# PSUM bank assignment for the split last down-projection tile and the final-norm transposes

A Trainium2 kernel in raw Bass, reviewed for correctness before it was run.

## The reference

~~~python
import math
import jax
import jax.numpy as jnp
from jax import lax
import numpy as np
D_MODEL = 1024
BATCH = 1
SEQ = 512
DEPTH = 2
RMS_EPS = 1e-6
ROPE_THETA = 500000.0
HEAD_DIM = 64
ROPE_DIMS = HEAD_DIM // 4
Q_BLOCK = 128
NEG_INF = -1e30
MLSTM_HEADS = 4
MLSTM_HEAD_DIM = D_MODEL // 2 // MLSTM_HEADS
MLSTM_W = MLSTM_HEADS * MLSTM_HEAD_DIM
MLSTM_CHUNK = 64
CONV_WIDTH = 4
DIFF_HEADS = 4
DIFF_HEAD_DIM = D_MODEL // 2 // DIFF_HEADS // 2
DIFF_W = DIFF_HEADS * 2 * DIFF_HEAD_DIM
NSA_HEADS = D_MODEL // HEAD_DIM
NSA_KV_HEADS = 4
NSA_HEAD_DIM = HEAD_DIM
NSA_Q_W = NSA_HEADS * NSA_HEAD_DIM
NSA_KV_W = NSA_KV_HEADS * NSA_HEAD_DIM
CMP_BLOCK = 32
CMP_STRIDE = 16
CMP_HIDDEN = 256
SEL_BLOCK = 64
N_SEL = 6
N_LOCAL = 2
WINDOW = 256
NSA_Q_BLOCK = 32
FORCE_SCORE = 1e4
FFN_HIDDEN = -(-8 * D_MODEL // (3 * 256)) * 256
EVEN_SPLITS = (2 * MLSTM_W, MLSTM_W, MLSTM_W, MLSTM_HEADS, MLSTM_HEADS, DIFF_W, DIFF_W, DIFF_W)
ODD_SPLITS = (NSA_Q_W,) + (NSA_KV_W,) * 6 + (3 * NSA_HEADS,)
kernel_name = "hybrid_mlstm_diffattn_nsa_swiglu"
def rmsnorm(x, g):
    xf = x.astype(jnp.float32)
    y = xf * lax.rsqrt(jnp.mean(xf * xf, axis=-1, keepdims=True) + RMS_EPS)
    return (y * g.astype(jnp.float32)).astype(x.dtype)
def split_cols(t, sizes):
    return jnp.split(t, np.cumsum(sizes)[:-1].tolist(), axis=-1)
def partial_rope(x, pos):
    half = ROPE_DIMS // 2
    inv_freq = ROPE_THETA ** (-jnp.arange(half, dtype=jnp.float32) / half)
    ang = pos.astype(jnp.float32)[:, None] * inv_freq[None, :]
    cos = jnp.cos(ang)[:, None, :]
    sin = jnp.sin(ang)[:, None, :]
    xr = x[..., :ROPE_DIMS].astype(jnp.float32)
    x1, x2 = xr[..., :half], xr[..., half:]
    rot = jnp.concatenate([x1 * cos - x2 * sin, x2 * cos + x1 * sin], axis=-1)
    return jnp.concatenate([rot.astype(x.dtype), x[..., ROPE_DIMS:]], axis=-1)
def causal_depthwise_conv(x, w):
    c = x.shape[-1]
    return lax.conv_general_dilated(
        x, w[:, None, :].astype(x.dtype), window_strides=(1,),
        padding=[(CONV_WIDTH - 1, 0)], dimension_numbers=("NWC", "WIO", "NWC"),
        feature_group_count=c)
def mlstm_chunkwise(q, k, v, log_i, log_f):
    B, H, S, dk = q.shape
    dv = v.shape[-1]
    L = MLSTM_CHUNK
    nc = S // L
    f32 = jnp.float32
    chunk = lambda t: jnp.moveaxis(t.astype(f32).reshape(B, H, nc, L, *t.shape[3:]), 2, 0)
    qc = chunk(q)
    kc = chunk(k) * (dk ** -0.5)
    vc = chunk(v)
    ic = chunk(log_i)
    bc = jnp.cumsum(chunk(log_f), axis=-1)
    causal = jnp.tril(jnp.ones((L, L), dtype=bool))
    def step(carry, inp):
        C, n, m = carry
        qt, kt, vt, bt, it = inp
        logw = jnp.where(causal, bt[..., :, None] - bt[..., None, :] + it[..., None, :], -jnp.inf)
        inter = bt + m[..., None]
        m_t = jnp.maximum(inter, jnp.max(logw, axis=-1))
        w_intra = jnp.exp(logw - m_t[..., None])
        w_inter = jnp.exp(inter - m_t)
        s = jnp.einsum('bhtd,bhsd->bhts', qt, kt) * w_intra
        num = jnp.einsum('bhts,bhsv->bhtv', s, vt) + w_inter[..., None] * jnp.einsum('bhvd,bhtd->bhtv', C, qt)
        den = jnp.sum(s, axis=-1) + w_inter * jnp.einsum('bhd,bhtd->bht', n, qt)
        h = num / jnp.maximum(jnp.abs(den), jnp.exp(-m_t))[..., None]
        b_last = bt[..., -1]
        g = b_last[..., None] - bt + it
        m_new = jnp.maximum(b_last + m, jnp.max(g, axis=-1))
        wk = jnp.exp(g - m_new[..., None])
        decay = jnp.exp(b_last + m - m_new)
        C_new = decay[..., None, None] * C + jnp.einsum('bhs,bhsv,bhsd->bhvd', wk, vt, kt)
        n_new = decay[..., None] * n + jnp.einsum('bhs,bhsd->bhd', wk, kt)
        return (C_new, n_new, m_new), h
    init = (jnp.zeros((B, H, dv, dk), f32), jnp.zeros((B, H, dk), f32), jnp.zeros((B, H), f32))
    _, hs = lax.scan(step, init, (qc, kc, vc, bc, ic))
    return hs.transpose(1, 0, 3, 2, 4).reshape(B, S, H, dv)
def diff_attention(q, k, v, lam):
    B, S, H, _, dk = q.shape
    nq = S // Q_BLOCK
    qb = jnp.moveaxis(q.reshape(B, nq, Q_BLOCK, H, 2, dk), 1, 0)
    kpos = jnp.arange(S)
    scale = dk ** -0.5
    def block(args):
        qi, start = args
        s = jnp.einsum('bqhjd,bkhjd->bhjqk', qi, k).astype(jnp.float32) * scale
        qpos = start + jnp.arange(Q_BLOCK)
        s = jnp.where(kpos[None, :] <= qpos[:, None], s, -jnp.inf)
        p = jax.nn.softmax(s, axis=-1)
        a = p[:, :, 0] - lam * p[:, :, 1]
        return jnp.einsum('bhqk,bkhv->bqhv', a.astype(v.dtype), v)
    out = lax.map(block, (qb, jnp.arange(nq) * Q_BLOCK))
    return jnp.moveaxis(out, 0, 1).reshape(B, S, H, v.shape[-1])
def mlstm_diff_mixer(y, pos, layer_idx, w_in, conv_w, b_igate, b_fgate, mlstm_norm,
                     lam_q1, lam_k1, lam_q2, lam_k2, diff_norm, w_out):
    B, S, _ = y.shape
    qk_m, v_m, o_m, i_pre, f_pre, q_d, k_d, v_d = split_cols(y @ w_in, EVEN_SPLITS)
    qk_m = jax.nn.silu(causal_depthwise_conv(qk_m, conv_w))
    q_m, k_m = jnp.split(qk_m, 2, axis=-1)
    heads = lambda t: t.reshape(B, S, MLSTM_HEADS, MLSTM_HEAD_DIM).transpose(0, 2, 1, 3)
    log_i = (i_pre + b_igate).astype(jnp.float32).transpose(0, 2, 1)
    log_f = jax.nn.log_sigmoid((f_pre + b_fgate).astype(jnp.float32)).transpose(0, 2, 1)
    h_m = mlstm_chunkwise(heads(q_m), heads(k_m), heads(v_m), log_i, log_f)
    h_m = rmsnorm(h_m, mlstm_norm).astype(y.dtype) * jax.nn.sigmoid(o_m).reshape(B, S, MLSTM_HEADS, MLSTM_HEAD_DIM)
    qd = partial_rope(q_d.reshape(B, S, 2 * DIFF_HEADS, DIFF_HEAD_DIM), pos).reshape(B, S, DIFF_HEADS, 2, DIFF_HEAD_DIM)
    kd = partial_rope(k_d.reshape(B, S, 2 * DIFF_HEADS, DIFF_HEAD_DIM), pos).reshape(B, S, DIFF_HEADS, 2, DIFF_HEAD_DIM)
    vd = v_d.reshape(B, S, DIFF_HEADS, 2 * DIFF_HEAD_DIM)
    lam_init = 0.8 - 0.6 * math.exp(-0.3 * layer_idx)
    lam = (jnp.exp(jnp.sum(lam_q1.astype(jnp.float32) * lam_k1.astype(jnp.float32)))
           - jnp.exp(jnp.sum(lam_q2.astype(jnp.float32) * lam_k2.astype(jnp.float32))) + lam_init)
    o_d = diff_attention(qd, kd, vd, lam)
    o_d = rmsnorm(o_d, diff_norm) * (1.0 - lam_init)
    mixed = jnp.concatenate([h_m.reshape(B, S, MLSTM_W), o_d.reshape(B, S, DIFF_W)], axis=-1)
    return mixed @ w_out
def compress_blocks(kv, pos_emb, w1, w2):
    B, S, G, d = kv.shape
    r = CMP_BLOCK // CMP_STRIDE
    n_chunks = S // CMP_STRIDE
    n_cmp = n_chunks - r + 1
    ch = kv.reshape(B, n_chunks, CMP_STRIDE, G, d)
    blocks = jnp.concatenate([ch[:, j:j + n_cmp] for j in range(r)], axis=2)
    blocks = blocks + pos_emb[None, None, :, None, :]
    flat = blocks.transpose(0, 1, 3, 2, 4).reshape(B, n_cmp, G, CMP_BLOCK * d)
    return jax.nn.silu(flat @ w1) @ w2
def selection_cover(seq):
    r = CMP_BLOCK // CMP_STRIDE
    n_cmp = seq // CMP_STRIDE - r + 1
    n_blk = seq // SEL_BLOCK
    cs = np.arange(n_cmp) * CMP_STRIDE
    bs = np.arange(n_blk) * SEL_BLOCK
    inter = np.minimum(cs[:, None] + CMP_BLOCK, bs[None, :] + SEL_BLOCK) - np.maximum(cs[:, None], bs[None, :])
    return jnp.asarray(np.clip(inter, 0, None) / CMP_BLOCK, dtype=jnp.float32)
def nsa_mixer(y, pos, w_in, cmp_pos_k, cmp_w1_k, cmp_w2_k, cmp_pos_v, cmp_w1_v, cmp_w2_v, b_gate, w_out):
    B, S, _ = y.shape
    G, HPG, d = NSA_KV_HEADS, NSA_HEADS // NSA_KV_HEADS, NSA_HEAD_DIM
    scale = d ** -0.5
    q, k_c, v_c, k_s, v_s, k_w, v_w, gate_pre = split_cols(y @ w_in, ODD_SPLITS)
    kvh = lambda t: t.reshape(B, S, G, d)
    q = q.reshape(B, S, NSA_HEADS, d)
    q_rot = partial_rope(q, pos)
    kc = compress_blocks(kvh(k_c), cmp_pos_k, cmp_w1_k, cmp_w2_k)
    vc = compress_blocks(kvh(v_c), cmp_pos_v, cmp_w1_v, cmp_w2_v)
    n_cmp = kc.shape[1]
    cmp_end = jnp.arange(n_cmp) * CMP_STRIDE + (CMP_BLOCK - 1)
    n_blk = S // SEL_BLOCK
    n_sel = min(N_SEL, n_blk)
    cover = selection_cover(S)
    k_blocks = partial_rope(kvh(k_s), pos).reshape(B, n_blk, SEL_BLOCK, G, d).transpose(0, 3, 1, 2, 4)
    v_blocks = kvh(v_s).reshape(B, n_blk, SEL_BLOCK, G, d).transpose(0, 3, 1, 2, 4)
    pad = ((0, 0), (WINDOW, 0), (0, 0), (0, 0))
    kw_pad = jnp.pad(partial_rope(kvh(k_w), pos), pad)
    vw_pad = jnp.pad(kvh(v_w), pad)
    gates = jax.nn.sigmoid(gate_pre.reshape(B, S, NSA_HEADS, 3) + b_gate).reshape(B, S, G, HPG, 3)
    bi = jnp.arange(B)[:, None, None, None]
    gi = jnp.arange(G)[None, :, None, None]
    jb = jnp.arange(n_blk)
    nq = S // NSA_Q_BLOCK
    Qb = NSA_Q_BLOCK
    to_blocks = lambda t: jnp.moveaxis(t.reshape(B, nq, Qb, G, HPG, t.shape[-1]), 1, 0)
    def block(args):
        qp, qr, g, start = args
        qpos = start + jnp.arange(Qb)
        s_c = jnp.einsum('bqghd,bngd->bghqn', qp, kc).astype(jnp.float32) * scale
        vis_c = cmp_end[None, :] <= qpos[:, None]
        p_c = jax.nn.softmax(jnp.where(vis_c, s_c, NEG_INF), axis=-1) * vis_c
        o_c = jnp.einsum('bghqn,bngd->bqghd', p_c.astype(vc.dtype), vc)
        imp = jnp.einsum('bghqn,nj->bgqj', p_c, cover)
        rel = (qpos // SEL_BLOCK)[:, None] - jb[None, :]
        forced = (jb[None, :] == 0) | ((rel >= 0) & (rel < N_LOCAL))
        score = jnp.where(rel >= 0, jnp.where(forced, FORCE_SCORE, imp), -1.0)
        _, idx = lax.top_k(score, n_sel)
        k_g = k_blocks[bi, gi, idx].reshape(B, G, Qb, n_sel * SEL_BLOCK, d)
        v_g = v_blocks[bi, gi, idx].reshape(B, G, Qb, n_sel * SEL_BLOCK, d)
        kp = (idx[..., None] * SEL_BLOCK + jnp.arange(SEL_BLOCK)).reshape(B, G, Qb, n_sel * SEL_BLOCK)
        mask_s = (kp <= qpos[None, None, :, None])[:, :, None]
        s_s = jnp.einsum('bqghd,bgqmd->bghqm', qr, k_g).astype(jnp.float32) * scale
        p_s = jax.nn.softmax(jnp.where(mask_s, s_s, NEG_INF), axis=-1)
        o_s = jnp.einsum('bghqm,bgqmd->bqghd', p_s.astype(v_g.dtype), v_g)
        kwin = lax.dynamic_slice_in_dim(kw_pad, start, WINDOW + Qb, axis=1)
        vwin = lax.dynamic_slice_in_dim(vw_pad, start, WINDOW + Qb, axis=1)
        kp_w = start - WINDOW + jnp.arange(WINDOW + Qb)
        dist = qpos[:, None] - kp_w[None, :]
        mask_w = (dist >= 0) & (dist < WINDOW) & (kp_w[None, :] >= 0)
        s_w = jnp.einsum('bqghd,bkgd->bghqk', qr, kwin).astype(jnp.float32) * scale
        p_w = jax.nn.softmax(jnp.where(mask_w, s_w, NEG_INF), axis=-1)
        o_w = jnp.einsum('bghqk,bkgd->bqghd', p_w.astype(vwin.dtype), vwin)
        return g[..., 0:1] * o_c + g[..., 1:2] * o_s + g[..., 2:3] * o_w
    out = lax.map(block, (to_blocks(q), to_blocks(q_rot), to_blocks(gates), jnp.arange(nq) * Qb))
    return jnp.moveaxis(out, 0, 1).reshape(B, S, NSA_Q_W) @ w_out
def swiglu_ffn(h, norm_g, w_gate, w_up, w_down):
    y = rmsnorm(h, norm_g)
    return (jax.nn.silu(y @ w_gate) * (y @ w_up)) @ w_down
def setup_inputs(seed: int = 0) -> dict:
    key = jax.random.key(seed)
    keys = iter(jax.random.split(key, 64))
    nrm = lambda shape, s: jax.random.normal(next(keys), shape, jnp.float32) * s
    gain = lambda shape: 1.0 + nrm(shape, 0.02)
    D = D_MODEL
    p0 = sum(EVEN_SPLITS)
    p1 = sum(ODD_SPLITS)
    d = NSA_HEAD_DIM
    return {
        "x": nrm((BATCH, SEQ, D), 1.0),
        "l0_mix_norm": gain((D,)),
        "l0_w_in": nrm((D, p0), D ** -0.5),
        "l0_conv_w": nrm((CONV_WIDTH, 2 * MLSTM_W), CONV_WIDTH ** -0.5),
        "l0_b_igate": nrm((MLSTM_HEADS,), 0.1),
        "l0_b_fgate": 3.0 + nrm((MLSTM_HEADS,), 0.5),
        "l0_mlstm_norm": gain((MLSTM_HEADS, MLSTM_HEAD_DIM)),
        "l0_lam_q1": nrm((DIFF_HEAD_DIM,), 0.1),
        "l0_lam_k1": nrm((DIFF_HEAD_DIM,), 0.1),
        "l0_lam_q2": nrm((DIFF_HEAD_DIM,), 0.1),
        "l0_lam_k2": nrm((DIFF_HEAD_DIM,), 0.1),
        "l0_diff_norm": gain((DIFF_HEADS, 2 * DIFF_HEAD_DIM)),
        "l0_w_out": nrm((MLSTM_W + DIFF_W, D), (MLSTM_W + DIFF_W) ** -0.5),
        "l0_ffn_norm": gain((D,)),
        "l0_w_gate": nrm((D, FFN_HIDDEN), D ** -0.5),
        "l0_w_up": nrm((D, FFN_HIDDEN), D ** -0.5),
        "l0_w_down": nrm((FFN_HIDDEN, D), FFN_HIDDEN ** -0.5),
        "l1_mix_norm": gain((D,)),
        "l1_w_in": nrm((D, p1), D ** -0.5),
        "l1_cmp_pos_k": nrm((CMP_BLOCK, d), 0.02),
        "l1_cmp_w1_k": nrm((CMP_BLOCK * d, CMP_HIDDEN), (CMP_BLOCK * d) ** -0.5),
        "l1_cmp_w2_k": nrm((CMP_HIDDEN, d), CMP_HIDDEN ** -0.5),
        "l1_cmp_pos_v": nrm((CMP_BLOCK, d), 0.02),
        "l1_cmp_w1_v": nrm((CMP_BLOCK * d, CMP_HIDDEN), (CMP_BLOCK * d) ** -0.5),
        "l1_cmp_w2_v": nrm((CMP_HIDDEN, d), CMP_HIDDEN ** -0.5),
        "l1_b_gate": nrm((NSA_HEADS, 3), 0.1),
        "l1_w_out": nrm((NSA_Q_W, D), NSA_Q_W ** -0.5),
        "l1_ffn_norm": gain((D,)),
        "l1_w_gate": nrm((D, FFN_HIDDEN), D ** -0.5),
        "l1_w_up": nrm((D, FFN_HIDDEN), D ** -0.5),
        "l1_w_down": nrm((FFN_HIDDEN, D), FFN_HIDDEN ** -0.5),
        "final_norm": gain((D,)),
    }
def reference(x, l0_mix_norm, l0_w_in, l0_conv_w, l0_b_igate, l0_b_fgate, l0_mlstm_norm,
              l0_lam_q1, l0_lam_k1, l0_lam_q2, l0_lam_k2, l0_diff_norm, l0_w_out,
              l0_ffn_norm, l0_w_gate, l0_w_up, l0_w_down,
              l1_mix_norm, l1_w_in, l1_cmp_pos_k, l1_cmp_w1_k, l1_cmp_w2_k,
              l1_cmp_pos_v, l1_cmp_w1_v, l1_cmp_w2_v, l1_b_gate, l1_w_out,
              l1_ffn_norm, l1_w_gate, l1_w_up, l1_w_down, final_norm):
    pos = jnp.arange(x.shape[1], dtype=jnp.int32)
    mix_norms = (l0_mix_norm, l1_mix_norm)
    mix_params = (
        (l0_w_in, l0_conv_w, l0_b_igate, l0_b_fgate, l0_mlstm_norm,
         l0_lam_q1, l0_lam_k1, l0_lam_q2, l0_lam_k2, l0_diff_norm, l0_w_out),
        (l1_w_in, l1_cmp_pos_k, l1_cmp_w1_k, l1_cmp_w2_k,
         l1_cmp_pos_v, l1_cmp_w1_v, l1_cmp_w2_v, l1_b_gate, l1_w_out),
    )
    ffn_params = (
        (l0_ffn_norm, l0_w_gate, l0_w_up, l0_w_down),
        (l1_ffn_norm, l1_w_gate, l1_w_up, l1_w_down),
    )
    h = x
    for layer in range(DEPTH):
        y = rmsnorm(h, mix_norms[layer])
        if layer % 2 == 0:
            h = h + mlstm_diff_mixer(y, pos, layer, *mix_params[layer])
        else:
            h = h + nsa_mixer(y, pos, *mix_params[layer])
        h = h + swiglu_ffn(h, *ffn_params[layer])
    return rmsnorm(h, final_norm)
_drawn_inputs = setup_inputs
def setup_inputs(seed=0):
    import zlib
    import numpy as np
    out = dict(_drawn_inputs(seed))
    spreads = {}
    factors = {'l0_b_igate': 64.0,
     'l0_mlstm_norm': 7.226,
     'l0_lam_k1': 97.92,
     'l0_lam_q2': 6.933,
     'l0_lam_k2': 8.0,
     'l0_diff_norm': 4.838,
     'l0_ffn_norm': 3.962,
     'l1_mix_norm': 8.0,
     'l1_cmp_pos_k': 8.0,
     'l1_cmp_pos_v': 63.36,
     'l1_b_gate': 5.958,
     'l1_ffn_norm': 14.546,
     'final_norm': 24.435,
     'l0_lam_q1': 12.935}
    for name, (base, spread) in spreads.items():
        noise = np.random.default_rng([zlib.crc32(name.encode()), seed]).standard_normal(out[name].shape)
        drawn = base * np.exp(spread * noise) if base else spread * noise
        out[name] = jnp.asarray(drawn.astype(out[name].dtype))
    for name, factor in factors.items():
        out[name] = (out[name] * factor).astype(out[name].dtype)
    return out
~~~

## The kernel before

This version failed with a data race:

~~~text
PsumBankConflict: PSUM bank conflict (core 0): DVE READ(acc1) and the earlier PE WRITE(acc1) both use PSUM bank 1, partitions 0-31, and nothing orders them: the earlier instruction is PE instruction #6144 and engine DVE is only synchronized with PE instructions through #6125. Two engines may not access one 2048-byte PSUM bank within the same 32-partition quadrant at the same time, reads included and whether or not their bytes overlap (here partitions 0-127 on PE and 0-127 on DVE): the bank is one single-ported RAM per partition and the hardware does not arbitrate. On trn2 the NEFF runs to completion and NRT reports TRAINIUM_NC_ERROR_TYPE_PSUM_COLLISION (NRT_EXEC_COMPLETED_WITH_ERR, code 1004), a colliding read can return corrupted data and a colliding Activation or DVE write is mostly dropped; measured for every pairing of a PE write, an Activation read or write and a DVE read or write in one block, clean across quadrants and across banks. Order the two with a semaphore wait, or put them on different banks. (neuron-cc's scheduler fences such pairs, in a pass concourse does not run; Tile serializes the accesses to each PSUM bank.)
Prior Instruction I-5358 :  PE Matmult out=[dt.float32@acc1_set+256:[[512, 128], [1, 256]]] in=[dt.float32r@ffn_high_119_set+3328:[[11264, 128], [1, 256]], dt.float32r@w_high0_59_set+768:[[1408, 128], [1, 128]]] start_tensor_calc=False stop_tensor_calc=False tile_size=(128, 128) tile_position=(0, 0) 
[cut]
~~~

Parts that the change does not touch are left out, as marked.

~~~python
from contextlib import ExitStack
import concourse.bass as bass
from concourse import mybir
ALU = mybir.AluOpType
ACT = mybir.ActivationFunctionType
AX = mybir.AxisListType
F32 = mybir.dt.float32
F32R = mybir.dt.float32r
P = 128
D = 1024
T = 512
KT = D // P
TT = T // P
FFN = 2816
HT = FFN // P
HALF = HT // 2
EPS = 1e-6
BIG = 1e30
GROUPS, HEADS, HD = 4, 16, 64
NSEL = 6
NCMP, CPAD = 31, 32
CHUNKS = 16
CCOLS = GROUPS * NCMP
LAM_INIT = 0.2
UNIT = HALF * P
RAW, SPL = 4, 2
ABANKS = 4
C_CONV, C_MLN, C_DFN, C_POSK, C_POSV, PROWS = 40, 72, 76, 80, 96, 112
GAIN = [0, 8, 16, 24, 32]
K_IDENT, K_ONES, K_ROPEC, K_ROPES, K_CAUSAL, K_WIN = 0, 128, 256, 768, 1280, 1792
K_CADD, K_VIS, K_TRI, K_SEL, K_KLT, K_SA, K_SB, K_HALF, K_END = 2176, 2304, 2336, 2464, 2976, 3040, 3048, 3056, 3088
# ... lines 32 to 66 left out
STAGES = [("QK", 8), ("IF", 1), ("VM", 4), ("O", 4), ("QD", 4), ("KD", 4), ("VD", 4), ("WO0", 8),
          ("UP0", 2 * HT), ("DN0", 16), ("KC", 2), ("VC", 2), ("GT", 1), ("Q", 8), ("C1K", 4), ("KS", 2),
          ("KW", 2), ("C1V", 4), ("VSW", 4), ("WO1", 8), ("UP1", 2 * HT), ("DN1", 16)]
FIRST = {}
UNITS = 0
# ... lines 72 to 74 left out
WIDTH = {"IF": KT * 8, "GT": KT * 48, "DN0": UNIT, "DN1": UNIT}
# ... lines 76 to 84 left out
TILES = ([("X", b) for b in range(8)] + [("PAR", 0)] + [("QK", m) for m in range(8)] + [("IF", 0)]
# ... lines 86 to 93 left out
         + [("OC", k) for k in range(8)] + [("OB", k) for k in range(16)]
         + [("WO1", m) for m in range(8)] + [("UP1", t) for t in range(2 * HT)] + [("DN1", m) for m in range(8)])
STEPS0 = 22
HEAD_TURN = [2 * h + d for d in range(2) for h in range(4)]
LEAVES = {4 * h + 5 + 2 * d: (2 * h + d, 4 * d + h) for h in range(4) for d in range(2)}
def plan_banks():
    bank, used, nxt = {}, [0] * ABANKS, 0
    for kind, k in TILES:
        if kind in ("DN0", "DN1"):
            b, nxt = k % 2, 2
        elif kind in ("UP0", "UP1"):
# ... lines 105 to 110 left out
BANK = plan_banks()
SWAP = [i + 8 if i < 8 else i - 8 if i < 16 else i for i in range(32)]
SET_ORDER = [(3, 1), (2, 1), (2, 0), (3, 0), (1, 1), (1, 0), (0, 1), (0, 0)]
NSETS = TT * 2 * HEADS
# ... lines 115 to 133 left out
def trunk(nc, A, consts, out):
    with ExitStack() as ctx:
# ... lines 136 to 142 left out
        def S(name):
            if name not in sems:
                sems[name] = ctx.enter_context(nc.semaphore(name))
            return sems[name]
        kc = place("shape_constants", K_END)
        par = place("feature_params", PROWS)
        hT = place("residual", KT * T)
        y_at = at[0]
        yh = place("y_high", KT * T, F32R)
        yl = place("y_low", KT * T, F32R)
        rinv = place("rinv", T)
        raw = [place(f"raw{s}", UNIT) for s in range(RAW)]
        wh = [place(f"w_high{s}", UNIT, F32R) for s in range(SPL)]
        wl = [place(f"w_low{s}", UNIT, F32R) for s in range(SPL)]
        tmp = [place(f"work{s}", 516) for s in range(4)]
        rcol = place("rcol", 4)
# ... lines 159 to 162 left out
        lams = place("lam_sums", 2)
        lame = place("lam_exps", 2)
        neglam = place("neg_lambda", 4)
        w2k = place("w2k", 256)
        w2v = place("w2v", 128)
        ucol = place("u_col", 16)
        emcol = place("exp_negm_col", 16)
        dencol = place("den_col", 16)
        hss = place("head_sumsq", 32)
        hrc = place("head_rms", 32)
        gates = place("gates", 192)
        nmx = place("neg_max", 16)
        rsum = place("row_sum", 16)
        coef = place("coef", 16)
        kcd = place("kc_dup", 128)
        hid = place("cmp_hidden", 256)
        neghalf = place("neg_half", 32)
        arena = at[0]
        assert arena + 4 * 2 * HT * T <= nc.sbuf_usable_end, (arena + 4 * 2 * HT * T, nc.sbuf_usable_end)
        def row(name, first, rows, dt=F32):
            return place(name, rows * T, dt, arena + 4 * first * T)
        qk = row("qk_m", 0, 8)
        vm = row("v_m", 8, 4)
        so = row("sig_o", 12, 4)
        qd = row("q_d", 16, 4)
        kd = row("k_d", 20, 4)
        vd = row("v_d", 24, 4)
        sn = [row(f"diff_score{s}", 28 + s, 1) for s in range(8)]
        grow = row("gate_rows", 28, 8)
        xnat = row("x_rows", 28, 8)
        nmb = row("neg_m_rows", 36, 4)
        ipre, fpre = row("i_pre", 40, 1)[0:4, :], row("f_pre", 41, 1)[0:4, :]
        prow = row("param_rows", 36, 1)
        lamv = row("lam_vectors", 37, 1)
        xsq = row("x_squares", 38, 2)
        dbuf = [row(f"decay{s}", 40 + s, 1) for s in range(2)]
        wbuf = [row(f"weight{s}", 42 + s, 1) for s in range(2)]
        dg = [row(f"diag{s}", 40 + s, 1) for s in range(4)]
        Gh = row("ffn_high", 0, HT, F32R)
        Gl = row("ffn_low", HT, HT, F32R)
        qraw = row("q_raw", 0, 8)
        gpre = row("gate_pre", 7, 1)[0:48, :]
        selm = row("sel_mask", 0, 4)
        tk = row("topk_work", 4, 2)
        qrot = row("q_rot", 8, 8)
        ksd = row("k_sel_dup", 16, 4)
        kwd = row("k_win_dup", 20, 4)
        vsw = row("v_sel_win", 24, 4)
        oacc = row("o_rows", 28, 8)
        kvd = [row("k_cmp_dup", 28, 4), row("v_cmp_dup", 32, 4)]
        kph = row("cmp_in_high", 36, 4, F32R)
        kpl = row("cmp_in_low", 40, 4, F32R)
        sr = [row(f"score{s}", 36 + s if s < 3 else 6, 1) for s in range(4)]
        eT = [row(f"probs_T{s}", 39 + s if s < 3 else 7, 1) for s in range(4)]
        vcb = row("vc_blocks", 42, 2)
        vhid = [row(f"v_hidden{s}", 28 + s, 1) for s in range(2)]
        cT = [row(f"cmp_probs_T{i}", 36 + i, 1) for i in range(TT)]
        hg = place("h_gained", KT * T, F32, y_at)
        orow = place("out_rows", KT * T, F32, y_at + 4 * KT * T)
        abank = [ctx.enter_context(nc.psum_tensor(f"acc{b}", [P, T], F32)) for b in range(ABANKS)]
        aux = ctx.enter_context(nc.psum_tensor("aux", [P, 4, T], F32))
        ident = kc[:, K_IDENT:K_IDENT + P]
        ones = kc[:, K_ONES:K_ONES + P]
        ropec, ropes = kc[:, K_ROPEC:K_ROPEC + T], kc[:, K_ROPES:K_ROPES + T]
        FIN = [[abank[2], abank[3]], [aux[:, 2, :], aux[:, 3, :]], [abank[0], aux[:, 1, :]], [abank[2], abank[3]]]
        def num(k):
            return (qk if k < 4 else qd)[:, (k % 4) * T:(k % 4 + 1) * T]
        def rows(name):
            return A[name].rearrange("(k p) n -> p k n", p=P)
        w_in0, w_in1 = rows("l0_w_in"), rows("l1_w_in")
        w_out = [rows("l0_w_out"), rows("l1_w_out")]
        w_gate = [rows("l0_w_gate"), rows("l1_w_gate")]
        w_up = [rows("l0_w_up"), rows("l1_w_up")]
        w_down = [rows("l0_w_down"), rows("l1_w_down")]
        w1 = {"C1K": rows("l1_cmp_w1_k"), "C1V": rows("l1_cmp_w1_v")}
        def ps(tile):
            return abank[BANK[tile][0]]
        def col(m, n=P):
            return slice(m * n, (m + 1) * n)
        def tcol(m):
            return slice(m * T, (m + 1) * T)
        def bank_free(tile):
            return S(f"bank_free{BANK[tile][0]}")
        def wait_bank(eng, tile, it=0, per=0):
            n = BANK[tile][1]
            if n:
                eng.wait_ge(bank_free(tile), n + it * per)
        def wait_taken(eng, tile, it=0, per=0):
            eng.wait_ge(bank_free(tile), BANK[tile][1] + 1 + it * per)
        def wait_unit(eng, u, it=0, per=0):
            eng.wait_ge(S("unit_done"), u + 1 + it * per)
        def width(u):
            return WIDTH.get(stage_of(u)[0], KT * P)
        def load(eng, u, view, src, it=0, per=0):
            if u >= RAW:
                eng.wait_ge(S("split_low"), u - RAW + 1 + it * per)
            eng.dma_start(view, src).then_inc(S(f"raw_in{u % RAW}"), 16)
        def if_columns(w):
            return w[:, 0:KT * 64].rearrange("p (k g h) -> p k g h", g=2, h=32)[:, :, :, 0:4]
        def split_high(act, u, it=0, per=0):
            if u >= UNITS:
                return
            w = width(u)
            act.wait_ge(S(f"raw_in{u % RAW}"), 16 * loads_in_slot(u) + it * (16 * per // RAW))
            if u >= SPL:
                wait_unit(act, u - SPL, it, per)
            dst, src = wh[u % SPL][:, 0:w], raw[u % RAW][:, 0:w]
            if u == FIRST["IF"]:
                dst, src = if_columns(wh[u % SPL]), src.rearrange("p (k g h) -> p k g h", g=2, h=4)
            act.activation(dst, src, ACT.Copy).then_inc(S("split_high"), 1)
        def split_low(dve, u, it=0, per=0):
            if u >= UNITS:
                return
            w = width(u)
            dve.wait_ge(S("split_high"), u + 1 + it * per)
            dst, src, high = wl[u % SPL][:, 0:w], raw[u % RAW][:, 0:w], wh[u % SPL][:, 0:w]
            if u == FIRST["IF"]:
                dst, high = if_columns(wl[u % SPL]), if_columns(wh[u % SPL])
                src = src.rearrange("p (k g h) -> p k g h", g=2, h=4)
            dve.tensor_tensor(dst, src, high.bitcast(F32), ALU.subtract).then_inc(S("split_low"), 1)
        def cmp_view(v, c):
            return kvd[v].rearrange("p (g t) -> p g t", t=T)[:, :, 2 * c:2 * c + 16 * (NCMP - 1) + 1:16]
        def take_probs(eng, n):
            i, win, h = set_of(n)
            w = set_tiles(i, win) * P
            eng.wait_ge(S("s_turned"), n + 1)
            if n >= 4:
                eng.wait_ge(S("s_sum"), n - 3)
            if on_act(n):
# ... lines 292 to 365 left out
        def _(pe):
            def mm3(o, ah, al, bh, bl, first, last):
                pe.matmul(o, ah, bh, start=first, stop=False)
                pe.matmul(o, ah, bl, start=False, stop=False)
                return pe.matmul(o, al, bh, start=False, stop=last)
            def unit_split(u, it=0, per=0):
                pe.wait_ge(S("split_low"), u + 1 + it * per)
            def feature_unit(u, tile, y_ready=None, it=0, per=0, uses=0):
# ... lines 374 to 376 left out
                for k in range(KT):
                    if y_ready:
                        pe.wait_ge(S(y_ready[0]), y_ready[1] + k)
                    mm = mm3(ps(tile)[:, :], wh[s][:, col(k)], wl[s][:, col(k)], yh[:, tcol(k)], yl[:, tcol(k)],
                             k == 0, k == KT - 1)
                mm.then_inc(S("unit_done"), 1)
            def token_unit(u, tiles, j):
                s = u % SPL
                unit_split(u)
                for i, tile in enumerate(tiles):
                    if j == 0:
                        wait_bank(pe, tile)
                    for kk in range(2):
                        k = 2 * j + kk
                        y = slice(k * T + i * P, k * T + (i + 1) * P)
                        mm = mm3(ps(tile)[:, :], yh[:, y], yl[:, y], wh[s][:, tcol(kk)], wl[s][:, tcol(kk)],
                                 k == 0, k == KT - 1)
                mm.then_inc(S("unit_done"), 1)
            def narrow_unit(u, tile, n):
# ... lines 396 to 398 left out
                for k in range(KT):
                    mm = mm3(ps(tile)[0:n, :], wh[s][:, k * n:(k + 1) * n], wl[s][:, k * n:(k + 1) * n],
                             yh[:, tcol(k)], yl[:, tcol(k)], k == 0, k == KT - 1)
                mm.then_inc(S("unit_done"), 1)
# ... lines 403 to 521 left out
                    mlstm_scores(n)
                if 1 <= n < 17:
                    mlstm_sum(n - 1)
                if 3 <= n < 19:
                    diff_sum(n - 3)
                if 2 <= n < 18:
                    diff_turn(n - 2)
                if n - 1 in LEAVES:
                    turn = LEAVES[n - 1][0]
                    if n < 16:
                        pe.wait_ge(S("m_weight"), n + 1)
                    else:
                        pe.wait_ge(S("head_ss_taken"), turn)
                    head_squares(turn)
            for h in range(8):
                pe.wait_ge(S("head_diag"), h + 1)
                wait_bank(pe, ("HB", h))
                pe.matmul(ps(("HB", h))[:, :], ones, dg[h % 4], start=True, stop=True).then_inc(S("head_rows"), 1)
            def out_projection(layer):
                u0 = FIRST[f"WO{layer}"]
                for m in range(8):
                    if m == 0 and layer == 0:
                        feature_unit(u0, ("WO0", 0), ("mix_low", 1))
                    else:
                        if m == 0:
                            pe.wait_ge(S("mix_low"), 16)
                        feature_unit(u0 + m, (f"WO{layer}", m))
            def ffn(layer):
                n = 1 + 2 * layer
                u0, up = FIRST[f"UP{layer}"], f"UP{layer}"
                feature_unit(u0, (up, 0), ("y_low", 8 * n + 1))
                norm_columns(2 * layer + 1)
                feature_unit(u0 + 1, (up, 1))
                norm_rows(n)
                feature_unit(u0 + 2, (up, 2))
                feature_unit(u0 + 3, (up, 3))
                with pe.Fori(0, HT // 2 - 1) as it:
                    for c in range(4):
                        feature_unit(u0 + 4 + c, (up, 4 + c), None, it, 4, 1)
                u0, dn = FIRST[f"DN{layer}"], f"DN{layer}"
                def down_unit(c, it):
                    u, tile, half = u0 + c, (dn, c // 2), c % 2
                    unit_split(u, it, 4)
                    if half == 0:
                        wait_bank(pe, tile, it, 1)
                    pe.wait_ge(S("ffn_low"), HT * layer + (HT - 6 if half == 0 else HT))
                    for k in range(HALF):
                        g = tcol(half * HALF + k)
                        mm = mm3(ps(tile)[:, :], wh[u % SPL][:, col(k)], wl[u % SPL][:, col(k)],
                                 Gh[:, g], Gl[:, g], half == 0 and k == 0, half == 1 and k == HALF - 1)
                    mm.then_inc(S("unit_done"), 1)
                with pe.Fori(0, 4 - layer) as it:
                    for c in range(4):
                        down_unit(c, it)
                if layer == 1:
                    down_unit(0, 3)
                    down_unit(1, 3)
                    last_tile(u0 + 14)
            def fin_turn(i, m, sem=None):
                f = m * T + i * P
                mm = pe.transpose(FIN[i][m // 4][:, col(m % 4)], hg[:, f:f + P], ident)
                if sem:
                    mm.then_inc(S(sem), 1)
            def last_tile(u0):
                def product(c, h):
                    u = u0 + c
                    tokens = slice(256 * h, 256 * h + 256)
                    if h == 0:
                        unit_split(u)
                    for k in range(HALF):
                        g = slice((c * HALF + k) * T + 256 * h, (c * HALF + k) * T + 256 * h + 256)
                        mm = mm3(ps(("DN1", 7))[:, tokens], wh[u % SPL][:, col(k)], wl[u % SPL][:, col(k)],
                                 Gh[:, g], Gl[:, g], c == 0 and k == 0, c == 1 and k == HALF - 1)
                    if c == 1:
                        mm.then_inc(S("half_done"), 1)
                def early_turns(i):
                    for m in range(7):
                        fin_turn(i, m, "fin_low" if m == 3 else None)
                def late_sums(h):
                    pe.wait_ge(S("half_square"), h + 1)
                    for i in (2 * h, 2 * h + 1):
                        mm = pe.matmul(aux[:, 0, 2 * i:2 * i + 2], tmp[2][:, col(i)], ones[:, 0:2],
                                       start=False, stop=True, skip_group_check=True)
                    mm.then_inc(S("half_cols"), 1)
                    pe.wait_ge(S("half_gained"), h + 1)
                wait_bank(pe, ("DN1", 7))
                product(0, 0)
                pe.wait_ge(S("gained"), 7)
                wait_taken(pe, ("UP1", 2 * HT - 2))
                wait_taken(pe, ("UP1", 2 * HT - 1))
                early_turns(0)
                early_turns(1)
                pe.wait_ge(S("sq_sum"), 27 + 8)
                for i in range(TT):
                    pe.matmul(aux[:, 0, 2 * i:2 * i + 2], tmp[0][:, col(i)], ones[:, 0:2],
                              start=(i == 0), stop=False, skip_group_check=True)
                product(1, 0)
                product(0, 1)
                late_sums(0)
                fin_turn(0, 7, "fin_high")
                fin_turn(1, 7, "fin_high")
                wait_taken(pe, ("DN1", 6))
                early_turns(2)
                product(1, 1)
                pe.wait_ge(S("out_low"), 1)
                pe.wait_ge(S("out_high"), 1)
                early_turns(3)
                late_sums(1)
                fin_turn(2, 7, "fin_high")
                fin_turn(3, 7, "fin_high")
            out_projection(0)
            ffn(0)
            u = FIRST["KC"]
            feature_unit(u, ("KC", 0), ("y_low", 17))
            norm_columns(2)
            feature_unit(u + 1, ("KC", 1))
            norm_rows(2)
            for m in range(2):
                feature_unit(FIRST["VC"] + m, ("VC", m))
            narrow_unit(FIRST["GT"], ("GT", 0), 48)
            for m in range(8):
                feature_unit(FIRST["Q"] + m, ("Q", m))
                if m == 0:
                    wait_taken(pe, ("GT", 0))
                    wait_bank(pe, ("GTT", 0))
                    for i in range(TT):
                        mm = pe.transpose(ps(("GTT", 0))[:, 48 * i:48 * i + 48], gpre[:, col(i)], ident[0:48, 0:48])
                    mm.then_inc(S("gates_turned"), 1)
            def hidden_unit(name, j):
                u = FIRST[name] + j
                unit_split(u)
                if j == 0:
                    wait_bank(pe, (name, 0))
                    wait_bank(pe, (name, 1))
                for cc in range(4):
                    c = 4 * j + cc
                    pe.wait_ge(S("cmp_low"), CHUNKS * (name == "C1V") + c + 1)
                    for hc in range(2):
                        w = slice(cc * 256 + hc * P, cc * 256 + (hc + 1) * P)
                        mm = mm3(ps((name, hc))[:, 0:CCOLS], wh[u % SPL][:, w], wl[u % SPL][:, w],
                                 kph[:, c * CCOLS:(c + 1) * CCOLS], kpl[:, c * CCOLS:(c + 1) * CCOLS],
                                 c == 0, c == CHUNKS - 1)
                mm.then_inc(S("unit_done"), 1)
            for j in range(4):
                hidden_unit("C1K", j)
            feature_unit(FIRST["KS"], ("KS", 0))
            wait_taken(pe, ("C1K", 0))
            wait_taken(pe, ("C1K", 1))
            pe.wait_ge(S("pads"), 1)
            pe.wait_ge(S("small_in"), 13 * 16)
            wait_bank(pe, ("KCD", 0))
            for hc in range(2):
                mm = pe.matmul(ps(("KCD", 0))[:, 0:P], w2k[:, col(hc)], hid[:, col(hc)],
                               start=(hc == 0), stop=(hc == 1))
            mm.then_inc(S("kc_product"), 1)
            feature_unit(FIRST["KS"] + 1, ("KS", 1))
            feature_unit(FIRST["KW"], ("KW", 0))
            feature_unit(FIRST["KW"] + 1, ("KW", 1))
            for j in range(4):
                hidden_unit("C1V", j)
            def cmp_scores(i):
                if i == 0:
                    wait_taken(pe, ("KCD", 0))
                else:
                    pe.wait_ge(S("c_masked"), i)
                for h in range(HEADS):
# ... lines 688 to 790 left out
        def _(act):
            def norm_y(n, m, it=0):
                act.activation(yh[:, tile_at(m, it)], hT[:, tile_at(m, it)], ACT.Copy,
                               scale=par[:, gain_at(n, m, it)]).then_inc(S("y_high"), 1)
            def square(n, m, it=0):
                if 9 * (n - 1) + m:
                    act.wait_ge(S("sq_sum"), 9 * (n - 1) + m + it * 2)
                act.activation(tmp[1 + m % 2][:, 0:T], hT[:, tile_at(m, it)], ACT.Square).then_inc(S("sq"), 1)
            def norm_rows(n):
                act.wait_ge(S("norm_rows"), n + 1)
# ... lines 801 to 803 left out
            for i in range(TT):
# ... lines 805 to 810 left out
                b = 2 * i + 1
                act.activation(hT.rearrange("p (m t) -> p m t", t=T)[:, 4:8, col(i)],
                               ps(("X", b))[:, :].rearrange("p (m t) -> p m t", t=P), ACT.Copy)\
                   .then_inc(bank_free(("X", b)), 1)
# ... lines 815 to 940 left out
            def down_post(layer, m, it=0):
# ... lines 942 to 946 left out
                else:
                    act.activation(hg[:, tile_at(m, it)], hT[:, tile_at(m, it)], ACT.Copy,
                                   scale=par[:, gain_at(n, m, it)]).then_inc(S("gained"), 1)
                square(n, m, it)
# ... lines 951 to 1058 left out
            for h in range(2):
                tokens = slice(7 * T + 256 * h, 7 * T + 256 * h + 256)
                act.wait_ge(S("half_added"), h + 1)
                if h == 0:
                    act.wait_ge(S("sq_sum"), 27 + 7)
                act.activation(tmp[2][:, 256 * h:256 * h + 256], hT[:, tokens], ACT.Square)\
                   .then_inc(S("half_square"), 1)
                act.activation(hg[:, tokens], hT[:, tokens], ACT.Copy, scale=par[:, gain_at(4, 7)])\
                   .then_inc(S("half_gained"), 1)
                act.wait_ge(S("out_scale"), h + 1)
                for i in (2 * h, 2 * h + 1):
                    act.wait_ge(S("fin_high"), i + 1)
                    act.activation(orow[:, i * D + T:i * D + 2 * T], FIN[i][1][:, :], ACT.Copy,
                                   scale=rcol[:, i:i + 1]).then_inc(S("out_high"), 1)
        @block.vector
        def _(dve):
            def norm_low(n, m, it=0, step=1):
                dve.wait_ge(S("y_high"), 8 * n + m + 1 + it * 2)
                dve.scalar_tensor_tensor(out=yl[:, tile_at(m, it, 2)], in0=hT[:, tile_at(m, it, 2)],
                                         scalar=par[:, gain_at(n, m, it)],
                                         in1=yh[:, tile_at(m, it, 2)].bitcast(F32),
# ... lines 1080 to 1099 left out
            for b in range(0, 8, 2):
                i = b // 2
                dve.wait_ge(S("x_turned"), b + 1)
                dve.tensor_copy(hT.rearrange("p (m t) -> p m t", t=T)[:, 0:4, col(i)],
                                ps(("X", b))[:, :].rearrange("p (m t) -> p m t", t=P)).then_inc(bank_free(("X", b)), 1)
            dve.wait_ge(S("par_turned"), 1)
# ... lines 1106 to 1127 left out
            def post(u):
# ... lines 1129 to 1232 left out
                elif name in ("WO0", "WO1"):
                    wait_unit(dve, u)
                    dve.tensor_tensor(hT[:, tcol(j)], ps((name, j))[:, :], hT[:, tcol(j)], ALU.add)\
                       .then_inc(bank_free((name, j)), 1)
                    if j == 7:
# ... lines 1238 to 1318 left out
            def down_post(layer, m, it=0):
                wait_unit(dve, FIRST[f"DN{layer}"] + 2 * m + 1, it, 4)
                tile = (f"DN{layer}", m)
                dve.tensor_tensor(hT[:, tile_at(m, it, 2)], ps(tile)[:, :], hT[:, tile_at(m, it, 2)], ALU.add)\
                   .then_inc(bank_free(tile), 1)
                if layer == 0:
# ... lines 1325 to 1508 left out
                                      g.unsqueeze(2).to_broadcast([P, 8, HD]), ALU.mult).then_inc(bank_free(tile), 1)
            cmp_out(0)
            cmp_out(1)
            def set_max(n):
                i, win, h = set_of(n)
                w = set_tiles(i, win) * P
                if n >= 4:
                    dve.wait_ge(S("s_turned"), n - 3)
                dve.wait_ge(S("s_scores"), n + 1)
                if win:
                    mask = kc[:, K_WIN + 3 * P - w:K_WIN + 3 * P]
                elif i < TT - 1:
                    mask = kc[:, K_CAUSAL + T - w:K_CAUSAL + T]
                else:
                    mask = selm[:, tcol(h // 4)]
                    if h % 4 == 0:
                        dve.wait_ge(S("topk"), 16)
                dve.tensor_tensor_reduce(sr[n % 4][:, 0:w], aux[:, n % 2, 0:w], mask, -(HD ** -0.5), BIG,
                                         ALU.add, ALU.min, nmx[:, n % 16:n % 16 + 1]).then_inc(S("s_max"), 1)
            def batch_out(b):
                i, win, h = set_of(8 * b)
                half, c = h // 8, 8 * (b % 2)
                tile = ("OB", b)
                dve.wait_ge(S("s_sum"), 8 * b + 8)
                dve.reciprocal(coef[:, c:c + 8], rsum[:, c:c + 8]).then_inc(S("s_recip"), 1)
                dve.wait_ge(S("s_recip"), b + 1)
                dve.tensor_tensor(coef[:, c:c + 8], coef[:, c:c + 8], gate_of(i, half, 1 + win), ALU.mult)\
                   .then_inc(S("s_coef"), 1)
                dve.wait_ge(S("s_coef"), b + 1)
                if b >= 2:
                    dve.wait_ge(S("o_added"), b - 1)
                dve.tensor_tensor(tmp[b % 2][:, 0:T].rearrange("p (h d) -> p h d", d=HD),
                                  ps(tile)[:, :].rearrange("p (h d) -> p h d", d=HD),
                                  coef[:, c:c + 8].unsqueeze(2).to_broadcast([P, 8, HD]), ALU.mult)\
                   .then_inc(bank_free(tile), 1)
            for n in range(0, NSETS + 8, 2):
                if n < NSETS:
                    set_max(n)
                    set_max(n + 1)
                if n == 0:
                    cmp_out(2)
                    cmp_out(3)
                elif n < 34:
                    select_step(n // 2 - 1)
                for m in (n - 4, n - 3):
                    if 0 <= m < NSETS and not on_act(m):
                        take_probs(dve, m)
                if n >= 14 and (n - 14) % 8 == 0:
                    batch_out((n - 14) // 8)
            for q in range(8):
                i, half = TT - 1 - q // 2, q % 2
                dve.wait_ge(S("mix_high"), 8 + q + 1)
                dve.tensor_tensor(yl.rearrange("p (m t) -> p m t", t=T)[:, 4 * half:4 * half + 4, col(i)],
                                  aux[:, 2 + q % 2, :].rearrange("p (m t) -> p m t", t=P),
                                  yh.bitcast(F32).rearrange("p (m t) -> p m t", t=T)[:, 4 * half:4 * half + 4, col(i)],
                                  ALU.subtract).then_inc(S("mix_low"), 1)
            for u in range(FIRST["WO1"], FIRST["UP1"]):
                if u < FIRST["UP1"] - 1:
                    split_low(dve, u + SPL)
                post(u)
            ffn(1)
            for h in range(2):
                tokens = slice(256 * h, 256 * h + 256)
                dve.wait_ge(S("half_done"), h + 1)
                dve.tensor_tensor(hT[:, 7 * T + 256 * h:7 * T + 256 * h + 256], ps(("DN1", 7))[:, tokens],
                                  hT[:, 7 * T + 256 * h:7 * T + 256 * h + 256], ALU.add).then_inc(S("half_added"), 1)
                dve.wait_ge(S("half_cols"), h + 1)
                dve.tensor_scalar(msq[:, 2 * h:2 * h + 2],
                                  aux[:, 0, 4 * h:4 * h + 4].rearrange("p (i w) -> p i w", w=2)[:, :, 0],
                                  1.0 / D, EPS, ALU.mult, ALU.add).then_inc(S("msq"), 1)
                dve.wait_ge(S("out_scale"), h + 1)
                for i in (2 * h, 2 * h + 1):
                    dve.wait_ge(S("fin_low"), i + 1)
                    dve.tensor_scalar(orow[:, i * D:i * D + T], FIN[i][0][:, :], rcol[:, i:i + 1], None, ALU.mult)\
                       .then_inc(S("out_low"), 1)
        @block.gpsimd
        def _(pool):
            pool.memset(neghalf, -0.5).then_inc(S("half_ready"), 1)
            pool.wait_ge(S("half_ready"), 1)
            pool.dma_start(bif[0:4, 0:1], A["l0_b_igate"].unsqueeze(1)).then_inc(S("small_in"), 16)
            pool.dma_start(bif[0:4, 1:2], A["l0_b_fgate"].unsqueeze(1)).then_inc(S("small_in"), 16)
            pool.dma_start(bgate, A["l1_b_gate"].rearrange("h b -> (h b)").partition_broadcast(P))\
               .then_inc(S("small_in"), 16)
            for n, name in enumerate(("l0_lam_q1", "l0_lam_k1", "l0_lam_q2", "l0_lam_k2")):
                pool.dma_start(lamv[:, 64 * n:64 * n + 64], A[name].partition_broadcast(P)).then_inc(S("small_in"), 16)
            for hc in range(2):
                for dup in range(2):
                    pool.dma_start(w2k[:, hc * P + dup * HD:hc * P + (dup + 1) * HD],
                                  A["l1_cmp_w2_k"][hc * P:(hc + 1) * P, :]).then_inc(S("small_in"), 16)
                pool.dma_start(w2v[:, col(hc, HD)], A["l1_cmp_w2_v"][hc * P:(hc + 1) * P, :])\
                   .then_inc(S("small_in"), 16)
            def rms(n):
                pool.wait_ge(S("msq"), n + 1)
                pool.tensor_tensor(rcol, msq, neghalf[:, 0:4], ALU.pow).then_inc(S("rcol"), 1)
            def rope(r, src, dst):
                s = S("rope_done")
                pool.wait_ge(S("swapped"), r + 1)
                a, b = tmp[r % 2][:, 0:T], tmp[2 + r % 2][:, 0:T]
                pool.tensor_tensor(a, src, ropec, ALU.mult).then_inc(s, 1)
                pool.tensor_tensor(b, b, ropes, ALU.mult).then_inc(s, 1)
                pool.wait_ge(s, 3 * r + 2)
                pool.tensor_tensor(dst, a, b, ALU.add).then_inc(s, 1)
            def sum_square(n, m, it=0):
                base = 9 * (n - 1)
                pool.wait_ge(S("sq"), 8 * (n - 1) + m + 1 + it * 2)
                pool.wait_ge(S("sq_sum"), base + m + 1 + it * 2)
                pool.tensor_tensor(tmp[0][:, 0:T], tmp[0][:, 0:T], tmp[1 + m % 2][:, 0:T], ALU.add)\
                    .then_inc(S("sq_sum"), 1)
            def clear_sum(n):
                pool.wait_ge(S("sq"), 8 * (n - 1) + 1)
                pool.memset(tmp[0][:, 0:T], 0.0).then_inc(S("sq_sum"), 1)
            def ffn(layer):
                rms(1 + 2 * layer)
                def product(t, it=0):
                    pool.wait_ge(S("silu"), HT * layer + t + 1 + it * 2)
                    wait_taken(pool, (f"UP{layer}", 2 * t + 1), it, 1)
                    up = tmp[2 * (t % 2) + 1][:, 0:T]
                    pool.tensor_tensor(up, tmp[2 * (t % 2)][:, 0:T], up, ALU.mult).then_inc(S("ffn_prod"), 1)
                product(0)
                product(1)
                with pool.Fori(0, HT // 2 - 1) as it:
                    product(2, it)
                    product(3, it)
                n = 2 + 2 * layer
                clear_sum(n)
                with pool.Fori(0, KT // 2 - layer) as it:
                    sum_square(n, 0, it)
                    sum_square(n, 1, it)
                if layer == 1:
# ... lines 1638 to 1687 left out
_INS = ['x', 'l0_mix_norm', 'l0_w_in', 'l0_conv_w', 'l0_b_igate', 'l0_b_fgate', 'l0_mlstm_norm', 'l0_lam_q1',
# ... lines 1689 to 1692 left out
def kernel(**inputs):
# ... lines 1694 to 1699 left out
    for name in _INS:
        a = _np.ascontiguousarray(inputs[name])
        arrays[f"in_{name}_dram"] = a
        aps[name] = nc.dram_tensor(f"in_{name}_dram", a.shape, _mybir.dt.from_np(a.dtype), kind="ExternalInput").ap()
    arrays["shape_consts_dram"] = shape_constants()
    consts = nc.dram_tensor("shape_consts_dram", (P, K_END), _mybir.dt.float32, kind="ExternalInput").ap()
    out = nc.dram_tensor("out_0_dram", (1, T, D), _mybir.dt.float32, kind="ExternalOutput").ap()
# ... lines 1707 to 1710 left out
~~~

## The change

The last feature tile of the layer-1 down projection is computed in two 256-token halves, so that the final norm and output of the first half overlap the matmuls of the second. The change gives each half its own accumulator bank. Half 0 stays in the bank of `("DN1", 7)`, while half 1 moves to the bank of `("DN1", 6)` once that tile has been taken. The transposes of token block 2, which used that second bank, move to the bank that half 0 frees.

~~~diff
--- before.py
+++ after.py
@@ -223,9 +223,9 @@
         aux = ctx.enter_context(nc.psum_tensor("aux", [P, 4, T], F32))
         ident = kc[:, K_IDENT:K_IDENT + P]
         ones = kc[:, K_ONES:K_ONES + P]
         ropec, ropes = kc[:, K_ROPEC:K_ROPEC + T], kc[:, K_ROPES:K_ROPES + T]
-        FIN = [[abank[2], abank[3]], [aux[:, 2, :], aux[:, 3, :]], [abank[0], aux[:, 1, :]], [abank[2], abank[3]]]
+        FIN = [[abank[2], abank[3]], [aux[:, 2, :], aux[:, 3, :]], [abank[1], aux[:, 1, :]], [abank[2], abank[3]]]
         def num(k):
             return (qk if k < 4 else qd)[:, (k % 4) * T:(k % 4 + 1) * T]
         def rows(name):
             return A[name].rearrange("(k p) n -> p k n", p=P)
@@ -582,16 +582,17 @@
                 mm = pe.transpose(FIN[i][m // 4][:, col(m % 4)], hg[:, f:f + P], ident)
                 if sem:
                     mm.then_inc(S(sem), 1)
             def last_tile(u0):
+                last = [ps(("DN1", 7)), ps(("DN1", 6))]
                 def product(c, h):
                     u = u0 + c
                     tokens = slice(256 * h, 256 * h + 256)
                     if h == 0:
                         unit_split(u)
                     for k in range(HALF):
                         g = slice((c * HALF + k) * T + 256 * h, (c * HALF + k) * T + 256 * h + 256)
-                        mm = mm3(ps(("DN1", 7))[:, tokens], wh[u % SPL][:, col(k)], wl[u % SPL][:, col(k)],
+                        mm = mm3(last[h][:, tokens], wh[u % SPL][:, col(k)], wl[u % SPL][:, col(k)],
                                  Gh[:, g], Gl[:, g], c == 0 and k == 0, c == 1 and k == HALF - 1)
                     if c == 1:
                         mm.then_inc(S("half_done"), 1)
                 def early_turns(i):
@@ -615,13 +616,13 @@
                 for i in range(TT):
                     pe.matmul(aux[:, 0, 2 * i:2 * i + 2], tmp[0][:, col(i)], ones[:, 0:2],
                               start=(i == 0), stop=False, skip_group_check=True)
                 product(1, 0)
+                wait_taken(pe, ("DN1", 6))
                 product(0, 1)
                 late_sums(0)
                 fin_turn(0, 7, "fin_high")
                 fin_turn(1, 7, "fin_high")
-                wait_taken(pe, ("DN1", 6))
                 early_turns(2)
                 product(1, 1)
                 pe.wait_ge(S("out_low"), 1)
                 pe.wait_ge(S("out_high"), 1)
@@ -1569,9 +1570,9 @@
             ffn(1)
             for h in range(2):
                 tokens = slice(256 * h, 256 * h + 256)
                 dve.wait_ge(S("half_done"), h + 1)
-                dve.tensor_tensor(hT[:, 7 * T + 256 * h:7 * T + 256 * h + 256], ps(("DN1", 7))[:, tokens],
+                dve.tensor_tensor(hT[:, 7 * T + 256 * h:7 * T + 256 * h + 256], ps(("DN1", 7 - h))[:, tokens],
                                   hT[:, 7 * T + 256 * h:7 * T + 256 * h + 256], ALU.add).then_inc(S("half_added"), 1)
                 dve.wait_ge(S("half_cols"), h + 1)
                 dve.tensor_scalar(msq[:, 2 * h:2 * h + 2],
                                   aux[:, 0, 4 * h:4 * h + 4].rearrange("p (i w) -> p i w", w=2)[:, :, 0],
~~~

## The check

The check is the build for the chip, then a run in the instruction-level simulator with its race detector on. The run must end, and the outputs must be finite and agree with the reference within bounds. The ways it can end:

A. it passes
B. a data race: two accesses to the same memory (SBUF, PSUM or DRAM) that nothing orders, a PSUM bank conflict among them
C. a semaphore race: a wait that different increments can meet, or an increment or clear that is not ordered with a wait and can change what the wait sees
D. deadlock or hang: instructions wait on each other for ever, whether the build finds the cycle, the simulator stops, or the run times out
E. NaN or inf turns up in an output or on the way
F. wrong values: finite, but they differ from the reference by more than the check allows
G. a read of memory that was never written or still holds another tile's data, or an access out of bounds
H. the build refuses the kernel: no space, an operand or instruction that the hardware rules do not allow, or a check of the builder such as low-precision accumulation
I. the chip stops the program with an error

## The review, before the run

**Accumulator banks.** `plan_banks` gives DN tiles `k % 2`, so `("DN1", 7)` is `abank[1]` and `("DN1", 6)` is `abank[0]`. PE writes `last[h][:, tokens]` with `last = [ps(("DN1", 7)), ps(("DN1", 6))]`. DVE reads `ps(("DN1", 7 - h))[:, tokens]`. Both sides map h=0 to bank 1 columns 0:256 and h=1 to bank 0 columns 256:512. While DVE reads bank 1 after `half_done` 1, PE runs `product(0, 1)` in bank 0. The reported conflict is gone.

**Bank 0 reuse.** Tile 6 was accumulated by `down_unit(0, 3)` and `down_unit(1, 3)` and is read by DVE's `down_post`. `wait_taken(pe, ("DN1", 6))` now precedes `product(0, 1)`, the first new write. It cannot block: PE has already passed `pe.wait_ge(S("gained"), 7)`, and the seventh gain needs tile 6 to have been added to hT. Nothing writes bank 0 after `product(1, 1)`, so DVE's second read is alone there.

**Bank 1 reuse, the place that deserves the least trust.** `early_turns(2)` now writes `abank[1]`, and no direct wait on DVE stands before it. The order is transitive. DVE's add increments `half_added`, ACT waits for it before `half_square`, and `late_sums(0)` waits for `half_square` 1 and `half_gained` 1 before `early_turns(2)`. The half-0 group closed in `product(1, 0)`, so the transposes disturb no open accumulation. DVE reads `FIN[2][0]` only after `fin_low` 3, which is raised at m == 3 when all 512 columns are written. PE does not touch bank 1 again.

**Written bits.** Following the Trainium skill's page "PSUM — Partial Sum Buffer", a start clears the bits of a whole bank.
- Half 1 opens in bank 0 at `product(0, 1)` and continues in `product(1, 1)`. Between them PE writes only aux 0, bank 3, aux 3, bank 1 and aux 1.
- The sums in `aux[:, 0]` start once at i == 0. Columns for i = 1..3 overwrite cleared bits, `late_sums` adds to them, and no other start lands in that bank.

**Other FIN banks.**
- Block 0 uses banks 2 and 3, block 1 uses aux 2 and 3, block 2 uses bank 1 and aux 1, and block 3 uses banks 2 and 3 again.
- Block 3 waits for `out_low` 1 and `out_high` 1, which cover the reads of banks 2 and 3.
- DVE and ACT always read different banks within a block.

**aux bank 0.** DVE reads columns 0:4 after `half_cols` 1. `late_sums(1)` writes columns 4:8 after PE has waited for `out_low` 1. DVE issues that only after `out_scale` 1, hence after its `msq` read.

**Counts and deadlock.**
- `half_done`, `half_added`, `half_square`, `half_gained` and `half_cols` each rise once per half.
- `fin_low` and `fin_high` rise four times, in block order.
- `out_low` 1 needs `fin_low` 1 and `out_scale` 1. `out_high` 1 needs `fin_high` 1. All of these can be met before PE stops for them.
- DVE's second half needs `half_done` 2, and PE reaches that without help from DVE's second half. No cycle is visible.

**SBUF.**
- ACT writes `tmp[2]` after `sq_sum` 34, which covers the clear and m = 0..5, so Pool's read for m = 5 is done.
- PE reads `tmp[0]` after 35, which adds m = 6.
- The halves of hT, `tmp[2]` and hg are disjoint in bytes.
- Units 14 and 15 occupy both split slots, and no later unit overwrites them before their second pass.

**Numerics and shapes.** The products are the same and only the destination bank differs. Each half reads only columns it wrote. The RMS sum covers tiles 0..6 plus tile 7 per half. `abank[1]` has the shape of the bank it replaces in FIN.

**Not visible.** The Pool code for `out_scale` and the output DMA waits are left out, but the change does not touch them. The old run stopped at the first DVE half read, so code after that point rests on this reading.

Chances: A 0.88, B 0.04, C 0.02, D 0.01, E 0.005, F 0.025, G 0.01, H 0.005, I 0.005.

Forecast: A

## The result

The version passed the check. It also gave the right result on a Trainium2 chip.

## Why

The earlier failure fixes the fault this change had to remove. The reported PE write goes to `acc1_set+256` and reads `ffn_high_119_set+3328`. With 3328 = 6·512 + 256, the write belongs to `product(0, 1)` at c = 0, k = 6. It is the first of three matmuls in `mm3`, so it is the 19th matmul of that call. DVE was synchronized through PE instruction #6125, and 6125 + 19 = 6144, the number in the message. That fits #6125 being the last matmul of `product(1, 0)`, which raises `half_done` to 1. DVE then read half 0 from bank 1 while PE filled the other columns of the same bank with half 1. Disjoint columns do not help, because the rule is per bank and quadrant.

**The two halves.** PE writes through `last = [ps(("DN1", 7)), ps(("DN1", 6))]` and DVE reads `ps(("DN1", 7 - h))[:, tokens]`. By `b = k % 2` these are bank 1 for half 0 and bank 0 for half 1. The first half's read therefore overlaps only writes to bank 0. Had the DVE line kept tile 7, its second half would have read bank 1, which by then holds the transposes of block 2 (not run).

**Bank 0.** Its earlier contents are tile 6, read by DVE in `down_post`. `wait_taken(pe, ("DN1", 6))` now stands before `product(0, 1)`, the first new write. After `product(1, 1)` PE writes bank 0 no more, so the read after `half_done` 2 is alone there.

**Bank 0 between the passes.** Half 1 is open from `product(0, 1)` to `product(1, 1)`, and `early_turns(2)` lies between them. Moving `FIN[2][0]` to `abank[1]` keeps those transposes out. Four transposes of 128 columns cover all 512 columns. With the old entry they would have overwritten the partial sums in columns 256:512 (not run).

**Bank 1.** No PE wait between `product(1, 0)` and `early_turns(2)` is directly on DVE's read of bank 1, so the order is carried by a chain:
1. DVE's add of half 0 raises `half_added`.
2. ACT waits on `half_added` before the square that raises `half_square`.
3. `late_sums(0)` holds PE at `pe.wait_ge(S("half_square"), h + 1)`.

Only then do the transposes start. Issuing `early_turns(2)` before `late_sums(0)` would restore a conflict of the reported kind, again on bank 1 (not run). DVE reads the transposes after `fin_low` 3, raised at m == 3 when the bank's last column block is written.

**No cycle.** On PE, `late_sums(0)` precedes `product(1, 1)`, and the waits for `out_low` 1 and `out_high` 1 follow it. In the closing loops, DVE and ACT need `half_done` 1, `half_added` 1, `sq_sum` 34, `half_cols` 1, `out_scale` 1, `fin_low` 1 and `fin_high` 1 to raise these two. All the PE increments they need lie earlier in PE's order.

The evidence does not settle whether the moved `wait_taken` is needed. PE already waits for `gained` 7, and if ACT's gain of tile 6 follows DVE's add, bank 0 is free by then. The ACT lines that would show it are left out, and no run without the wait is shown. The Pool code for `out_scale` is also left out; the passing run covers it as a whole.

## On a chip

The correct result on a Trainium2 chip agrees with the simulator pass, though how many chip runs were made is not shown. A correct chip run leaves open timings that did not occur, and the Trainium skill's page "PSUM — Partial Sum Buffer" says the hardware neither arbitrates nor stalls on a bank collision. By the code, what closes this for the bank 0 and bank 1 hand-overs that the change makes is that they rest on semaphore waits and not on elapsed time.

## The review in hindsight

The forecast was right. The deciding step was the bank 1 paragraph: "no direct wait on DVE stands before it. The order is transitive." It took the new reuse that no direct wait guards and followed `half_added`, `half_square` and `late_sums(0)` to the end, instead of stopping at the missing direct wait. The check that only other banks are written between `product(0, 1)` and `product(1, 1)` closed the other new risk.

One step leans on lines that are not shown. "The seventh gain needs tile 6 to have been added to hT" is stated as settled, but the ACT lines that would order the gain after the add are left out. The conclusion that the wait cannot block does not depend on it alone, since DVE's release of tile 6 comes earlier in DVE's own order than anything in its closing loop.

The review also did not use the numbers in the failure message. The offset 3328 and the gap from #6125 to #6144 place the old conflict in `product(0, 1)`, which would have confirmed the diagnosis rather than leaving it to the bank map.

## What to carry to other kernels

When a bank conflict is cured by moving an accumulator to another bank, check three things: the last reader of the new bank, every other user of it while the accumulation is open, and the new user of the bank that was given up. A reuse without a direct wait can still be ordered through other engines; follow that chain link by link to a wait that stands before the first new write. Disjoint columns do not by themselves make unordered accesses of two engines to one PSUM bank and quadrant safe. Offsets and instruction numbers in a conflict message can often be turned back into the loop indices of the write.
